# A change to a kernel

A Trainium2 kernel in raw Bass. Each change is traced through the code before it is run; then its result is given, and at the end why.

## The inputs

From the reference program:

~~~python
D_MODEL = 1024
BATCH = 1
SEQ = 256
DEPTH = 2
GRID_W = 64
CTX_LEN = 256
EPS = 1e-6
ROPE_THETA = 10000.0
Q_BLOCK = 128
D_MIX = D_MODEL
DA_HEADS = 4
DA_QK = 32
DA_V = 2 * DA_QK
DA_WIDTH = DA_HEADS * DA_V
DA_IN = 2 * DA_HEADS * 2 * DA_QK + DA_HEADS * DA_V
SSD_HEADS = 8
SSD_P = 64
SSD_INNER = SSD_HEADS * SSD_P
SSD_GROUPS = 2
SSD_STATE = 64
SSD_CONV = 3
SSD_CHUNK = 128
SSD_CONV_DIM = SSD_INNER + 2 * SSD_GROUPS * SSD_STATE
SSD_IN = SSD_INNER + SSD_CONV_DIM + 2 * SSD_HEADS
MLA_HEADS = 4
MLA_Q_RANK = 256
MLA_KV_RANK = 128
MLA_NOPE = 64
MLA_ROPE = 32
MLA_V = 64
MLA_WIDTH = MLA_HEADS * MLA_V
MLA_IN = MLA_Q_RANK + MLA_KV_RANK + MLA_ROPE
MLA_SCALE = (MLA_NOPE + MLA_ROPE) ** -0.5
IN_WIDTH = DA_IN + SSD_IN + MLA_IN
N_EXPERTS = 16
N_GROUPS = 4
TOP_K = 2
D_EXPERT = 512
kernel_name = 'hybrid_dit_diffattn_ssd_mla_moe'
~~~

The reference program's inputs, by name, type and shape:

~~~text
x: float32 [1, 256, 1024]
c: float32 [1, 1024]
ctx: float32 [1, 256, 1024]
c_ctx: float32 [1024]
norm_mix_g: float32 [2, 1024]
norm_ffn_g: float32 [2, 1024]
w_mod: float32 [2, 1024, 6144]
b_mod: float32 [2, 6144]
w_in: float32 [2, 1024, 2480]
w_out: float32 [2, 1024, 1024]
da_lambda: float32 [2, 4, 32]
da_subln_g: float32 [2, 64]
ssd_conv_w: float32 [2, 3, 768]
ssd_conv_b: float32 [2, 768]
ssd_dt_bias: float32 [2, 2, 8]
ssd_a_log: float32 [2, 2, 8]
ssd_d: float32 [2, 8]
ssd_norm_g: float32 [2, 512]
mla_q_norm_g: float32 [2, 256]
mla_kv_norm_g: float32 [2, 128]
mla_w_uq: float32 [2, 256, 384]
mla_w_ukv: float32 [2, 128, 512]
router_w: float32 [1024, 16]
router_bias: float32 [16]
exp_w_gate: float32 [2, 16, 1024, 512]
exp_w_up: float32 [2, 16, 1024, 512]
exp_w_down: float32 [2, 16, 512, 1024]
final_norm_g: float32 [1024]
~~~

## The kernel

This version passes the check below. Parts that the changes do not touch are left out, as marked.

~~~python
import math
from contextlib import ExitStack
import numpy as np
import concourse.bass as bass
from concourse import mybir
ALU = mybir.AluOpType
ACT = mybir.ActivationFunctionType
F32 = mybir.dt.float32
I32 = mybir.dt.int32
BF16 = mybir.dt.bfloat16
AX = mybir.AxisListType
P = 128
DM = 1024
KT = DM // P
# ... lines 15 to 39 left out
HALF = DM // 2
# ... lines 41 to 45 left out
ROWS = 6144
ZERO_DMAS = 4
# ... lines 48 to 51 left out
def shape_constants():
    c = np.zeros((P, NCONST), np.float32)
# ... lines 54 to 94 left out
    per, rest = divmod(len(light), len(heavy))
    order = list(range(FIXED))
# ... lines 97 to 124 left out
def hybrid_dit_kernel(nc, consts, x, c, ctx, c_ctx, norm_mix_g, norm_ffn_g, w_mod, b_mod, w_in, w_out, da_lambda,
# ... lines 126 to 128 left out
    with ExitStack() as stack:
        def sb(name, *shape, dtype=F32):
            return stack.enter_context(nc.sbuf_tensor(name, list(shape), dtype))
        sems = {}
        def S(name, layer=None):
            key = name if layer is None else f"{name}_{layer}"
            if key not in sems:
                sems[key] = stack.enter_context(nc.semaphore(key))
            return sems[key]
# ... lines 138 to 145 left out
        ring = sb("ring", P, RING, SLOT)
# ... lines 147 to 158 left out
        zeros = sb("zeros", P, 256)
# ... lines 160 to 163 left out
        order = sb("order", P, NE, dtype=I32)
# ... lines 165 to 200 left out
        y_tok = take(TT * DM, 0).rearrange("p (t n) -> p t n", n=DM)
# ... lines 202 to 213 left out
        y_tok2 = take(TT * DM, SLOT).rearrange("p (t n) -> p t n", n=DM)
# ... lines 215 to 217 left out
        vecrows = take(DEPTH * P, 2 * TT * DM).rearrange("p (l n) -> p l n", l=DEPTH)
        tok = y_tok
        squares = take(KT * T, 0).rearrange("p (k t) -> p k t", t=T)
        slots = nc.dram_tensor("slots", (ROWS, DM), F32, kind="Internal").ap()
# ... lines 222 to 229 left out
        after = [("in", 1, n, 0) for n in ("x", "bcv", "dtm", "qk", "z")] + [("out", 1, n, 0) for n in range(2)]
        ring_at = {}
        def place_chunks(keys, at):
            for key in keys:
                if key[0] == "out" and key[2] == 0:
                    at += (2 - at) % RING
                ring_at[key] = at
# ... lines 237 to 284 left out
        def _(pe):
            def wait_chunk(key):
                i = ring_at[key]
# ... lines 288 to 358 left out
            def free_chunk(key, name):
                released[ring_at[key]] = (filled, entry[name] + 1)
# ... lines 361 to 623 left out
            def experts(l):
# ... lines 625 to 628 left out
                with pe.Fori(0, n_more + 1) as p:
# ... lines 630 to 656 left out
                    def project_down(b):
# ... lines 658 to 661 left out
                        w = downs[o % PAIRS].rearrange("p (f n) -> p f n", n=DM)
# ... lines 663 to 752 left out
        def _(dve):
# ... lines 754 to 767 left out
            def modulation(part):
# ... lines 769 to 776 left out
                tt(mod[:, l, 16 * g:16 * g + 16, :].rearrange("p (j s) c -> p j s c", s=4),
                   ps[:, MOD_BANK, :].rearrange("p (s j r) -> p j s r", s=4, j=4)[:, :, :, 0:2],
                   vec[:, l, 16 * g:16 * g + 16].rearrange("p (j s) -> p j s", s=4).unsqueeze(3)
                   .to_broadcast([P, 4, 4, 2]), ALU.add).then_inc(S("mod_placed"), 1)
                dve.wait_ge(S("mod_placed"), group + 1)
                if g != 1:
                    n, at_v = (0, V_GMIX) if g == 0 else (1, V_GFFN)
                    scale = mod[:, l, 8:16, :] if g == 0 else mod[:, l, 32:40, :]
                    stt(gain[:, l, n, :, :], scale, 1.0,
                        vec[:, l, at_v:at_v + KT].unsqueeze(2).to_broadcast([P, KT, 2]), ALU.add,
# ... lines 787 to 831 left out
            def take_steps(l):
# ... lines 833 to 835 left out
                emptied(tt(sc[:, 0, :].rearrange("p (d t h) -> p d t h", d=2, t=TT), bank,
                           bcast[:, l, B_DTB:B_DTB + 16].rearrange("p (d h) -> p d h", d=2).unsqueeze(2)
                           .to_broadcast([P, 2, TT, SSD_H]), ALU.add))
# ... lines 839 to 843 left out
            def latents_mean(l):
                c0 = P * FIRST_T[l]
                bank = claim(f"cqms{l}")
                emptied(ts(r_lat[:, 0, c0:T], bank[:, 0:T - c0], DM / QR, EPS, ALU.mult, ALU.add))
                bank = claim(f"ckvms{l}")
                emptied(ts(r_lat[:, 1, :], bank, DM / KVR, EPS, ALU.mult, ALU.add))
# ... lines 850 to 871 left out
            def rotate(l):
# ... lines 873 to 883 left out
                v.tensor_copy(km[NOPE:HD, 1:4, :], km[NOPE:HD, 0:1, :].to_broadcast([ROPE, 3, T])).then_inc(
# ... lines 885 to 890 left out
            def steps_end(l):
# ... lines 892 to 900 left out
                link(stt(sc[:, 2, 0:32].rearrange("p (t h) -> p t h", t=TT),
                         sc[:, 1, 0:32].rearrange("p (t h) -> p t h", t=TT), -1.0,
                         sc[:, 7, 0:8].unsqueeze(1).to_broadcast([P, TT, SSD_H]), ALU.mult, ALU.mult))
                stt(sc[:, 2, 32:64].rearrange("p (t h) -> p t h", t=TT),
                    sc[:, 1, 32:64].rearrange("p (t h) -> p t h", t=TT), -1.0,
                    sc[:, 7, 8:16].unsqueeze(1).to_broadcast([P, TT, SSD_H]), ALU.mult,
# ... lines 907 to 916 left out
            def scan_states(l):
# ... lines 918 to 923 left out
                for n, (d, t, nxt) in enumerate(state_steps(l)):
                    bank = claim(f"state{l}{n}")
                    for g in range(2):
                        r = slice(64 * g, 64 * g + 64)
                        dec = sc[r, 4, 32 * d + 8 * t + 4 * g:32 * d + 8 * t + 4 * g + 4]
                        last = tt(state[r, d, nxt, :].rearrange("p (h n) -> p h n", n=64),
                                  state[r, d, t, :].rearrange("p (h n) -> p h n", n=64),
                                  dec.unsqueeze(2).to_broadcast([64, 4, 64]), ALU.mult)
# ... lines 932 to 937 left out
            def scan_tiles(l):
                first = FIRST_T[l]
                for i, t in enumerate(range(first, TT)):
# ... lines 941 to 962 left out
                    for d, dst in ((1, y_two), (0, y_acc)):
                        last = tt(dst.rearrange("p (g h n) -> p g h n", g=2, h=4),
                                  ps[:, 5:7, 256 * d:256 * d + 256].rearrange("p g (h n) -> p g h n", h=4),
                                  sc[:, 3, 32 * d + 8 * t:32 * d + 8 * t + 8].rearrange("p (g h) -> p g h", g=2)
                                  .unsqueeze(3).to_broadcast([P, 2, 4, SSD_P]), ALU.mult)
# ... lines 968 to 1026 left out
            def take_out(l, g):
# ... lines 1028 to 1031 left out
                if kind == "ml":
                    tt(ob, bank, stats[:, 3, DA_H * g:DA_H * g + 4, 0:1].to_broadcast([P, DA_H, DA_V]),
# ... lines 1034 to 1039 left out
            def norm_out(l, g):
                kind, t, _, _ = attention_units(l)[DA_H * g]
                if kind == "da":
                    ob = o_sb[:, 0, :].rearrange("p (h n) -> p h n", n=DA_V)
                    dve.wait_ge(S("o_rstd"), units0 // 8 * l + t - FIRST_T[l] + 1)
                    tt(ob, ob, small[:, 12:16].unsqueeze(2).to_broadcast([P, DA_H, DA_V]),
# ... lines 1046 to 1096 left out
            def router(l):
                f = FIRST_T[l]
                lg, aff, sel, pair, w1, w2, w3, oh1, oh2, sm, key, msk = (rt[:, s, f:TT, :] for s in range(12))
# ... lines 1100 to 1110 left out
                link(tt(sel, aff, bcast[:, l, B_RB:B_RB + NE].unsqueeze(1).to_broadcast([P, n, NE]), ALU.add))
# ... lines 1112 to 1124 left out
                link(tt(gk, gs, gb.to_broadcast([P, n, 4]), ALU.is_equal))
                link(tt(gk, gk, cst[:, C_PG:C_PG + NG].unsqueeze(1).to_broadcast([P, n, 4]), ALU.mult))
                link(v.tensor_reduce(gb, gk, AX.X, ALU.max))
                link(tt(gk, gk, gb.to_broadcast([P, n, 4]), ALU.is_equal))
                for t in range(n):
                    last = v.tensor_copy(g4(msk)[:, t], gk[:, t, :].unsqueeze(2).to_broadcast([P, NG, 4]))
# ... lines 1131 to 1134 left out
                for oh in (oh1, oh2):
                    link(v.tensor_reduce(w3[:, :, 0:1], sm, AX.X, ALU.max))
                    link(tt(key, sm, w3[:, :, 0:1].to_broadcast([P, n, NE]), ALU.is_equal))
                    link(tt(key, key, cst[:, C_PE:C_PE + NE].unsqueeze(1).to_broadcast([P, n, NE]), ALU.mult))
                    link(v.tensor_reduce(w3[:, :, 0:1], key, AX.X, ALU.max))
                    link(tt(oh, key, w3[:, :, 0:1].to_broadcast([P, n, NE]), ALU.is_equal))
# ... lines 1141 to 1143 left out
                link(tt(key, oh1, aff, ALU.mult))
                link(tt(msk, oh2, aff, ALU.mult))
                link(v.tensor_reduce(gates[:, f:TT, 0:1], key, AX.X, ALU.add))
# ... lines 1147 to 1152 left out
                link(tt(pairs_of, full.unsqueeze(1).to_broadcast([P, NE, NE]),
                        full.unsqueeze(2).to_broadcast([P, NE, NE]), ALU.is_gt))
                link(v.tensor_reduce(rk, pairs_of, AX.X, ALU.add))
                link(stt(row, rk, 8.0, rk, ALU.min, ALU.add))
                link(stt(w1, row.unsqueeze(1).to_broadcast([P, n, NE]), 256.0, ps_pl, ALU.mult, ALU.add))
                link(tt(key, oh1, w1, ALU.mult))
                link(tt(msk, oh2, w1, ALU.mult))
                link(v.tensor_reduce(slot_sum[:, f:TT, 0:1], key, AX.X, ALU.add))
# ... lines 1161 to 1163 left out
                link(tt(pairs_of, rk.unsqueeze(1).to_broadcast([P, NE, NE]),
                        iota.unsqueeze(2).to_broadcast([P, NE, NE]), ALU.is_equal))
                link(tt(pairs_of, pairs_of, iota.unsqueeze(1).to_broadcast([P, NE, NE]), ALU.mult))
# ... lines 1167 to 1178 left out
                tt(gates[:, f:TT, :], gates[:, f:TT, :], w3[:, :, 0:1].to_broadcast([P, n, 2]),
# ... lines 1180 to 1202 left out
            v.memset(zeros[:, :], 0.0).then_inc(S("zeros_ready"), 1)
            v.memset(ones[:, :], 1.0).then_inc(S("ones_ready"), 1)
            v.memset(ones_mean[:, :], 1.0 / DM).then_inc(S("ones_ready"), 1)
# ... lines 1206 to 1257 left out
        def _(act):
# ... lines 1259 to 1367 left out
            def experts(l):
# ... lines 1369 to 1385 left out
                with act.Fori(0, n_more + 1) as p:
# ... lines 1387 to 1389 left out
                    def load_x(b):
                        act.wait_ge(S("x_turned", l), p * nb + (b + 1))
                        for half in range(2):
                            act.dma_start(x_blk[BLOCK * half:BLOCK * half + BLOCK, b % X_BUFFERS, :],
                                          slots[block_rows(b), HALF * half:HALF * half + HALF]).then_inc(
# ... lines 1395 to 1407 left out
                    def store_y(b):
                        act.wait_ge(S("y_ready", l), p * nb + (b + 3))
                        for half in range(2):
                            act.dma_start(slots[block_rows(b), HALF * half:HALF * half + HALF],
# ... lines 1412 to 1466 left out
        def _(pool):
            g = nc.gpsimd
            def hb(ap):
                return ap.unsqueeze(2).to_broadcast([P, SSD_H, SSD_P])
            def xs(t):
                return xbc[:, 0:4, P * t:P * t + P].rearrange("p m (a n) -> p m a n", a=2)
            def xb(ap):
                return ap.rearrange("p (m a) -> p m a", a=2).unsqueeze(3).to_broadcast([P, 4, 2, SSD_P])
            def experts(l):
                pool.wait_ge(S("zeros_stored"), 16 * ZERO_DMAS)
                pool.wait_ge(S("ut_taken"), ut_count(l, TT - 1, 1) + 1)
                pool.wait_ge(S("slots_ready"), l + 1)
                for t in range(FIRST_T[l], TT):
                    for k in range(2):
                        g.indirect_dma_start(slots, bass.IndirectOffsetOnAxis(ap=slot_ids[:, t, k:k + 1], axis=0),
                                             u_tok[:, t, :], None, bounds_check=ROWS - 1,
                                             oob_is_err=False).then_inc(S("scattered", l), 16)
                pool.wait_ge(S("all_stored", l), 1)
                for t in range(FIRST_T[l], TT):
                    for k, dst in enumerate((y_tok, y_tok2)):
                        g.indirect_dma_start(dst[:, t, :], None, slots,
                                             bass.IndirectOffsetOnAxis(ap=slot_ids[:, t, k:k + 1], axis=0),
                                             bounds_check=ROWS - 1, oob_is_err=False).then_inc(S(f"y_back{t}", l), 16)
# ... lines 1490 to 1494 left out
            for l in range(DEPTH):
# ... lines 1496 to 1503 left out
                for i, t in enumerate(range(first, TT)):
                    for d in range(2):
                        if i:
                            pool.wait_ge(S("y_summed", l), i)
                        g.tensor_tensor(ew[:, d, :, :], tri[d].unsqueeze(1).to_broadcast([P, SSD_H, P]),
                                        sc[:, 2, 32 * d + 8 * t:32 * d + 8 * t + 8].unsqueeze(2).to_broadcast(
# ... lines 1510 to 1515 left out
                    if i:
                        pool.wait_ge(S("y_gated", l), i)
                    g.tensor_tensor(y_skip.rearrange("p (m a n) -> p m a n", m=4, a=2), xs(t),
                                    xb(bcast[:, l, B_D:B_D + 8]), ALU.mult).then_inc(S("skip_ready", l), 1)
                    pool.wait_ge(evacuated, entry[f"cb{l}{t}1"] + 1)
                    for d in range(2):
                        pool.wait_ge(S("decay_exp", l), 2 * i + d + 1)
                        for gg in range(2):
                            part = ew[:, d, 4 * gg:4 * gg + 4, :]
                            last = g.tensor_tensor(part, part, gm[:, d, gg, :].unsqueeze(1).to_broadcast([P, 4, P]),
                                                   ALU.mult)
                        last.then_inc(S("w_ready", l), 1)
                experts(l)
        @block.sync
        def _(sp):
            held = {}
            def chunk_source(key):
                kind, l, n, k = key
                if kind == "mod":
                    return [(2 * 2048, w_mod[l].rearrange("(k p) n -> p k n", p=P)[:, 2 * k:2 * k + 2,
                                                                                 2048 * n:2048 * n + 2048], 0, 2048)]
                w = w_in[l].rearrange("(k p) n -> p k n", p=P)
                if kind == "out":
                    return [(SLOT, w_out[l].rearrange("(k p) n -> p k n", p=P)[:, :, 512 * n:512 * n + 512], 0, 512)]
                if n == "bcv":
                    return [(SLOT, w[:, :, COL_BC:COL_BC + 256], 0, 512), (SLOT, w[:, :, COL_V:COL_V + 256], 256, 512)]
                col, width = IN_COLS[n]
                return [(KT * width, w[:, :, col:col + width], 0, width)]
            def load(i, key):
                if i % RING in held:
                    sp.wait_ge(*held[i % RING])
                held[i % RING] = released[i]
                for total, src, a, row in chunk_source(key):
                    dst = ring[:, i % RING, 0:total].rearrange("p (k n) -> p k n", n=row)[:, :, a:a + src.shape[2]]
                    sp.dma_start(dst, src).then_inc(landed_sem(i), 16)
            def experts(l):
                nb = len(expert_blocks(l))
                gate = exp_w_gate[l].rearrange("e (p k) n -> p e (k n)", k=KT)
                up = exp_w_up[l].rearrange("e (p k) n -> p e (k n)", k=KT)
                down = exp_w_down[l].rearrange("e (h p j) n -> p e h (j n)", h=2, j=2)
                passes_left = nc.sync.alloc_register(f"passes_left_{l}")
                with sp.Fori(0, passes_left) as p:
                    def free_place(o):
                        return blocks_through(l, o - PAIRS) + nb if o >= PAIRS else blocks_through(l, last_of_pair(o))
                    def load_gate_up(o, e):
                        sp.wait_ge(S("gu_done", l), p * nb + free_place(o))
                        for i, w in enumerate((gate, up)):
                            sp.dma_start(pairs_gu[o % PAIRS][:, i:i + 1, :],
                                         w[:, bass.ds(e, 1), :]).then_inc(S(f"gu_landed{o % PAIRS}", l), 16)
                    def load_down(o, e):
                        sp.wait_ge(S("down_done", l), p * nb + free_place(o))
                        sp.dma_start(downs[o % PAIRS].rearrange("p (o h n) -> p o h n", o=1, h=2),
                                     down[:, bass.ds(e, 1), :, :]).then_inc(S(f"down_landed{o % PAIRS}", l), 16)
                    for slot in (0, 1):
                        sp.wait_ge(*held[slot])
                    load_gate_up(0, 0)
                    sp.wait_ge(S("o_placed"), (units0 * l + len(attention_units(l))) // DA_H)
                    load_down(0, 0)
                    for slot in (2, 3):
                        sp.wait_ge(*held[slot])
                    load_gate_up(1, 1)
                    sp.wait_ge(S("order_ready"), l + 1)
                    sp.wait_ge(S("passes_ready"), l + 1)
                    sp.wait_ge(S("scattered", l), 32 * (TT - FIRST_T[l]))
                    sp.wait_ge(S("x_landed1", l), 32)
                    nc.sync.reg_load(passes_left, passes[0:1, l:l + 1])
                    nc.sync.reg_add(passes_left, passes_left, 1)
                    load_down(1, 1)
                    for o, r in list(enumerate(rank_order(l)))[FIXED:]:
                        e = nc.sync.value_load(order[0:1, r:r + 1], min_val=0, max_val=NE - 1)
                        load_gate_up(o, e)
                        load_down(o, e)
                n_more = nc.sync.value_load(passes[0:1, l:l + 1], min_val=0, max_val=TT - 1)
                for slot in range(RING):
                    done = blocks_through(l, last_of_pair(slot // 2))
                    held[slot] = (S("gu_done", l), n_more * nb + (nb + done))
            def load_tokens(t):
                tokens = (ctx if t < 2 else x).rearrange("b (t p) n -> p (b t) n", p=P)
                sp.dma_start(tok[:, t, :], tokens[:, t % 2, :]).then_inc(S("tokens_landed", t), 16)
            sp.dma_start(ident, consts[:, 0:P]).then_inc(S("cond_landed"), 16)
# ... lines 1596 to 1612 stand in the diff
            experts(1)
            for t in (2, 3):
                for half in range(2):
                    sp.wait_ge(evacuated, entry[f"out{t}{half}"] + 1)
                    sp.dma_start(out.rearrange("b (t p) n -> p (b t) n", p=P)[:, t - 2, 512 * half:512 * half + 512],
                                 tok[:, t, 512 * half:512 * half + 512]).then_inc(S("out_stored"), 16)
            sp.wait_ge(S("out_stored"), 64)
_INS = ["x", "c", "ctx", "c_ctx", "norm_mix_g", "norm_ffn_g", "w_mod", "b_mod", "w_in", "w_out", "da_lambda",
        "da_subln_g", "ssd_conv_w", "ssd_conv_b", "ssd_dt_bias", "ssd_a_log", "ssd_d", "ssd_norm_g", "mla_q_norm_g",
        "mla_kv_norm_g", "mla_w_uq", "mla_w_ukv", "router_w", "router_bias", "exp_w_gate", "exp_w_up", "exp_w_down",
        "final_norm_g"]
def kernel(**inputs):
    import concourse.bacc as bacc
    from concourse.bass_utils import run_bass_kernel_spmd as run
    nc = bacc.Bacc("TRN2", target_bir_lowering=False, num_devices=1)
    arrays = {"in_constants": shape_constants()}
    args = [nc.dram_tensor("in_constants", (P, NCONST), F32, kind="ExternalInput").ap()]
    for name in _INS:
        a = np.ascontiguousarray(inputs[name])
        arrays[f"in_{name}"] = a
        args.append(nc.dram_tensor(f"in_{name}", a.shape, mybir.dt.from_np(a.dtype), kind="ExternalInput").ap())
    args.append(nc.dram_tensor("out_0", (1, NLAT, DM), F32, kind="ExternalOutput").ap())
    hybrid_dit_kernel(nc, *args)
    r = run(nc, [arrays], core_ids=[0])
    return r.results[0]["out_0"]
~~~

## The check

Each version is built for the chip and then run in the instruction-level simulator with its race detector on. The run must end, and the outputs must be finite and agree with the reference within bounds. A version can fail by a data race, a semaphore race, a deadlock, NaN or inf, wrong values, a read of memory that it has not written, or a refusal by the build. The simulator fills memory that was never written with NaN and refuses most reads of bytes that still belong to an earlier tile.

## Change 1, to the kernel above

~~~diff
--- before.py
+++ after.py
@@ -1596,17 +1596,16 @@
             for dst, src in cond_loads:
                 sp.dma_start(dst, src).then_inc(S("cond_landed"), 16)
             for key in chunks:
-                if key == ("in", 0, "z", 0):
-                    sp.wait_ge(S("zeros_ready"), 1)
-                    for k in range(ZERO_DMAS):
-                        n = ROWS * DM // (P * ZERO_DMAS * 256)
-                        sp.dma_start(slots.rearrange("(z p r) n -> z p (r n)", z=ZERO_DMAS, p=P)[k].rearrange(
-                            "p (r n) -> p r n", n=256), zeros[:, :].unsqueeze(1).to_broadcast([P, n, 256])).then_inc(
-                            S("zeros_stored"), 16)
                 load(ring_at[key], key)
                 if ring_at[key] < 2:
                     for t in range(2):
                         load_tokens(2 * ring_at[key] + t)
+            sp.wait_ge(S("zeros_ready"), 1)
+            for k in range(ZERO_DMAS):
+                n = ROWS * DM // (P * ZERO_DMAS * 256)
+                sp.dma_start(slots.rearrange("(z p r) n -> z p (r n)", z=ZERO_DMAS, p=P)[k].rearrange(
+                    "p (r n) -> p r n", n=256), zeros[:, :].unsqueeze(1).to_broadcast([P, n, 256])).then_inc(
+                    S("zeros_stored"), 16)
             experts(0)
             for key in after:
                 load(ring_at[key], key)
~~~

### Trace

1. The diff, hunk by hunk.
 - Removed: the `if key == ("in", 0, "z", 0):` block inside `for key in chunks`. It held one wait on `zeros_ready` and four DMAs from `zeros` (SBUF, [128, 256] fp32) to `slots` (DRAM, 6144 x 1024 fp32), each incrementing `zeros_stored` by 16.
 - Added: the same wait and four DMAs after the chunk loop and before `experts(0)`, on the same queue.
 - Unchanged: `load`, `load_tokens`, `ring_at`, all shapes, and the key order. No allocation, PSUM bank or ring slot changes.

2. Count and coverage of the DMAs. `n = 6144*1024 // (128*4*256)` = 6291456 // 131072 = 48. `slots` is viewed as (z p r) n with z=4, p=128, hence r = 6144/512 = 12 rows per partition, which is 12*1024 = 12288 elements. Split by 256 this gives 48 groups, matching `[P, 48, 256]` on the source side. The four indices k=0..3 cover all 6144 rows once, each row in one DMA only. The source repeats through a zero step, and the Trainium skill's DMA page allows a repeating source. Descriptors with 1024-byte runs come to about 128*48/16 = 384 per engine plus the completion, far under 65,535. The numbers are identical to the former place, and they also hold by themselves.

3. How often the block runs. Formerly it ran once if the key ("in", 0, "z", 0) occurs once in `chunks`; now it runs once unconditionally. The consumer is `pool.wait_ge(S("zeros_stored"), 16 * ZERO_DMAS)` = 64. Four increments of 16 give exactly 64, so the wait passes only when all four have landed in full. No lower threshold is used in any printed line, so four DMAs sharing one semaphore leave no partial count that could be mistaken for completion. For layer 1 the same wait is already satisfied.

4. The source bytes. `v.memset(zeros[:, :], 0.0).then_inc(S("zeros_ready"), 1)` writes `zeros` on the vector engine, and `sp.wait_ge(S("zeros_ready"), 1)` precedes the first DMA in the new place too. Could the later read meet another writer of `zeros`? It comes from `sb("zeros", P, 256)`, its own allocation and not a `take(...)` view over the ring or a shared arena. The printed lines show one writer only. Other uses in omitted vector lines cannot be seen; the visible ones raise no overlap.

5. The first question of substance: does any access to `slots` in layer 0 now come before the zeros? The scatter in pool `experts` is issued after the wait for 64, and the queue holds that wait before the DMA is issued. Rows the scatter writes are therefore written after the zeros land. This is ordered by a semaphore and not by position on the sync queue, so moving the zeros later cannot let them wipe out scattered rows.

6. The readers on the scalar queue. `load_x(b)` reads `slots[block_rows(b), ...]` after `x_turned` reaches `p*nb + b + 1`; the first loads, and any wait on `scattered` for them, stand in omitted lines. In the passing order they must have the scattered data, whose completion implies that the pool passed the wait for 64. An x block cannot hold tokens before the scatter, so a reader ordered behind `scattered` is ordered behind the zeros by the same chain. The store in `store_y` comes after `y_ready`, later still. The pool's gather waits for `all_stored`. No printed access to `slots` depended on the zeros merely being early in the sync queue.

7. Deadlock: can the chunk loop need something that happens only after `zeros_stored`? `load(i, key)` waits on `held[i % RING]`, which is the `released` pair `(filled, entry[name] + 1)` or similar of the chunk one ring round earlier, signalled from tensor engine progress. The visible placement rule puts the out chunk with n=0 at a slot with index 2 mod RING. Suppose the last loads are the two out chunks of layer 0: they wait for releases of earlier chunks, computed from the tensor work of layer 0 mixing.

8. Does that tensor work need the pool beyond its zero wait? In `for l in range(DEPTH)` the pool does its layer 0 work first (`ew`, `y_skip`, `w_ready` for each t) and calls `experts(l)` last. So when the pool stops at `zeros_stored` in layer 0, all its mixing work of that layer is issued. What remains on the pool is the scatter and gather, whose results serve the expert part. The mixing of layer 0 therefore proceeds to the output projection with the pool halted.

9. Could some chunk be released only after the scatter? `experts(0)` of the sync engine follows the loop in both versions, and it alone loads expert weights. A chunk load that waited for tensor work after the first expert blocks would have hung already. The remaining window is tensor work that needs `scattered` data but no expert weights, such as turning x blocks, placed before a chunk release. The sync `experts` waits for `held[0..3]` while loading the first weights, and the pool also waits for `slots_ready` from the router, which needs the output projection and hence the out chunks. The omitted lines that build `chunks` do not show whether any key follows the out chunks; nothing printed puts a release inside that window. Layer 1 chunks `in` and `out` are in `after`, which follows `experts(0)`.

10. The reverse cycle: does anything the zeros need wait on the pool? `zeros_ready` comes from a memset with the constants at the vector engine's start, independent of the pool. The new `sp.wait_ge(S("zeros_ready"), 1)` is thus long satisfied after the loop. The DMAs then are issued and `experts(0)` starts. Its loop waits for `S("scattered", 0)` = 32*TT when FIRST_T is 0; the zeros were issued before that wait on the same engine, so `zeros_stored` reaches 64, the pool passes, the scatters follow and `scattered` climbs. Had the zeros stood after `experts(0)` this would hang; they stand before it.

11. Other effects on the sync queue. The `z` chunk load no longer sits behind the zeros. Its order against its readers is through `landed_sem(i)`, and its overwrite is guarded by `held`; neither counted zero DMAs. Token loads for `ring_at < 2` remain tied to their keys. In `experts(0)`, `load_gate_up(0, 0)` may be in flight beside the zero DMAs; it writes an SBUF pair and they write DRAM, so no bytes are shared. Completion between them is unordered, yet each has its own semaphore.

12. Time. The zeros cover 25,165,824 bytes, so the first scatter may now wait for roughly 60 to 70 µs of writes that were formerly overlapped. That costs speed and not correctness.

13. Weighing. The riskiest new timing is the zero write to `slots` close to the scatter of layer 0, closed by `pool.wait_ge(S("zeros_stored"), 16 * ZERO_DMAS)`. The possible cycle is closed by the zeros standing before `experts(0)` and by the pool finishing its layer work before its own `experts(l)`. What is left is an unseen dependence in the omitted lines. The forecast is that the version passes, with a later start of the experts.

Verdict before the run: it passes the check (chance of passing: 92 in 100).

### Result

The version passed the check.

## Why change 1 passed

A near version failed with a data race:

~~~text
RaceCondition: Single-core race (core 0)
WRITE(slots) without proper synchronization with prior op WRITE(slots) that updates zeros_stored to 16, but this WRITE only waited on zeros_stored >= 0. Both are SDMA packets (numbered per (queue, engine) ring, over the whole run, in the order their producers registered them): prior is packets on HWDGE queue of SP (qSPDynamicHW) engines 0,1,2,3,4,5,6,7,8,9,10,11,12,13,14,15 (#6 on engine 0); current is packets on HWDGE queue of SP (qSPDynamicHW) engines 0,1,2,3,4,5,6,7,8,9,10,11,12,13,14,15 (#13 on engine 0): same ring (engine 0), but no packet from #6 up to (not including) #13 carries DMB or  [cut]
[cut]
~~~

From that version to this one:

~~~diff
--- before.py
+++ after.py
@@ -1601,10 +1601,10 @@
                     for t in range(2):
                         load_tokens(2 * ring_at[key] + t)
-                sp.wait_ge(S("zeros_ready"), 1)
-                for k in range(ZERO_DMAS):
-                    n = ROWS * DM // (P * ZERO_DMAS * 256)
-                    sp.dma_start(slots.rearrange("(z p r) n -> z p (r n)", z=ZERO_DMAS, p=P)[k].rearrange(
-                        "p (r n) -> p r n", n=256), zeros[:, :].unsqueeze(1).to_broadcast([P, n, 256])).then_inc(
-                        S("zeros_stored"), 16)
+            sp.wait_ge(S("zeros_ready"), 1)
+            for k in range(ZERO_DMAS):
+                n = ROWS * DM // (P * ZERO_DMAS * 256)
+                sp.dma_start(slots.rearrange("(z p r) n -> z p (r n)", z=ZERO_DMAS, p=P)[k].rearrange(
+                    "p (r n) -> p r n", n=256), zeros[:, :].unsqueeze(1).to_broadcast([P, n, 256])).then_inc(
+                    S("zeros_stored"), 16)
             experts(0)
             for key in after:
~~~

The clearing of `slots` could most easily have broken in its repeat count. Here `for k in range(ZERO_DMAS)` stands after the chunk loop and runs once. Each `[k]` of the `z=ZERO_DMAS` view is a separate quarter: 128 partitions × 12 rows = 1536 rows, and four quarters make 6144. No two of the four DMAs write the same bytes, so they need no wait between them.

In the near version the same lines sit inside `for key in chunks`, so each key clears `slots` again. The message reports two writes of `slots` on SP's queue: the prior one updates `zeros_stored` to 16, the current one waited only on `zeros_stored >= 0`. Likely these are the k = 0 DMAs of two loop trips. The wait on `zeros_ready` orders neither against the other. The Trainium skill's DMA page supports the rule: one queue does not order two DMAs' writes, a completion semaphore does.

Running once also makes 4 × 16 = 64 the final count, so `pool.wait_ge(S("zeros_stored"), 16 * ZERO_DMAS)` puts the scatter after all the zeros. With repeats, 64 could be met while zeros were still being written, which could erase scattered rows (not run). The DMAs also precede `experts(0)`, whose SP code waits for `scattered`.

On a chip. No chip run of this version is shown, and a pass in the simulator leaves that open.

The trace in hindsight. The forecast was right. Steps 2 and 3 decide it: every row is in one DMA, the block runs once, and 64 is the full count. Step 5 closes the scatter, and step 10 correctly finds that placing the zeros after `experts(0)` would hang (not run). The recounts hold: 48 groups, 384 data descriptors per engine for each DMA, 25,165,824 bytes.



Step 6 rested on left-out scalar lines, step 9 on the unseen building of `chunks`, and step 10 on the unseen lines before the `zeros` memset. The pass settles, for the simulator, steps 7 and 9's doubt about a cycle and step 6's doubt about readers. Step 12's time was not measured.

To carry over. When DMAs that fill a buffer move into or out of a loop, count how often they now run: disjoint slices need no mutual order, but a second trip rewrites the same bytes and can meet a consumer's fixed semaphore count early.
